# A change to a kernel

A Trainium2 kernel in Tile. Each change is traced through the code before it is run; then its result is given, and at the end why.

## The inputs

From the reference program:

~~~python
D_MODEL = 1024
BATCH = 1
SEQ = 1024
DEPTH = 1
DEC_BATCH = 8
DEC_SEQ = 1
PAST_LEN = 8192
PAGE_SIZE = 128
D_INNER_M = 2 * D_MODEL
P_M = 64
H_M = D_INNER_M // P_M
G_M = 4
HG_M = H_M // G_M
N_M = 128
CONV_M = D_INNER_M + 2 * G_M * N_M
H_G = 8
DK = 128
DV = 128
CONV_G = 2 * H_G * DK + H_G * DV
CONV_K = 4
CHUNK = 64
D_FF = ((8 * D_MODEL // 3 + 255) // 256) * 256
PLE_DIM = 256
DT_MIN = 0.001
DT_MAX = 0.1
EPS = 1e-6
IN_SIZES = (D_INNER_M, CONV_M, H_M, CONV_G, H_G * DV, H_G, H_G, 2 * D_MODEL)
N_IN = sum(IN_SIZES)
kernel_name = "hybrid_ssd_gdn_gated_merge_step"
_drawn_inputs = setup_inputs
def setup_inputs(seed: int = 0) -> dict:
    key = jax.random.key(seed)
    ks = iter(jax.random.split(key, 48))
    f32 = jnp.float32
    def nrm(shape, scale):
        return jax.random.normal(next(ks), shape, f32) * scale
    def gain(shape):
        return 1.0 + nrm(shape, 0.02)
    def dt_bias(shape):
        u = jax.random.uniform(next(ks), shape, f32)
        dt = jnp.exp(u * (math.log(DT_MAX) - math.log(DT_MIN)) + math.log(DT_MIN))
        return dt + jnp.log(-jnp.expm1(-dt))
    def a_log(shape):
        return jnp.log(jax.random.uniform(next(ks), shape, f32, 1.0, 16.0))
    L = DEPTH
    return {
        "x_prompt": nrm((BATCH, SEQ, D_MODEL), 1.0),
        "x_sample": nrm((DEC_BATCH, DEC_SEQ, D_MODEL), 1.0),
        "p_prompt": nrm((DEPTH, BATCH, SEQ, PLE_DIM), 1.0),
        "p_sample": nrm((DEPTH, DEC_BATCH, DEC_SEQ, PLE_DIM), 1.0),
        "state_ssm": nrm((DEPTH, DEC_BATCH, H_M, P_M, N_M), 0.1),
        "state_ssm_conv": nrm((DEPTH, DEC_BATCH, CONV_K - 1, CONV_M), 1.0),
        "state_gdn": nrm((DEPTH, DEC_BATCH, H_G, DK, DV), 0.1),
        "state_gdn_conv": nrm((DEPTH, DEC_BATCH, CONV_K - 1, CONV_G), 1.0),
        "norm_mix": gain((L, D_MODEL)),
        "w_in": nrm((L, D_MODEL, N_IN), D_MODEL ** -0.5),
        "ssm_conv_w": nrm((L, CONV_K, CONV_M), CONV_K ** -0.5),
        "ssm_conv_b": nrm((L, CONV_M), 0.01),
        "ssm_dt_bias": dt_bias((L, H_M)),
        "ssm_a_log": a_log((L, H_M)),
        "ssm_d": 1.0 + nrm((L, H_M), 0.1),
        "ssm_norm": gain((L, D_INNER_M)),
        "gdn_conv_w": nrm((L, CONV_K, CONV_G), CONV_K ** -0.5),
        "gdn_dt_bias": dt_bias((L, H_G)),
        "gdn_a_log": a_log((L, H_G)),
        "gdn_norm": gain((L, DV)),
        "w_branch_ssm": nrm((L, D_INNER_M, D_MODEL), D_INNER_M ** -0.5),
        "w_branch_gdn": nrm((L, H_G * DV, D_MODEL), (H_G * DV) ** -0.5),
        "w_out": nrm((L, D_MODEL, D_MODEL), D_MODEL ** -0.5),
        "norm_ffn": gain((L, D_MODEL)),
        "w_ffn_in": nrm((L, D_MODEL, 2 * D_FF), D_MODEL ** -0.5),
        "w_ffn_out": nrm((L, D_FF, D_MODEL), D_FF ** -0.5),
        "norm_pl": gain((L, D_MODEL)),
        "w_pl_gate": nrm((L, D_MODEL, D_MODEL), D_MODEL ** -0.5),
        "w_pl_proj": nrm((L, PLE_DIM, D_MODEL), PLE_DIM ** -0.5),
        "norm_final": gain((D_MODEL,)),
    }
def setup_inputs(seed=0):
    import zlib
    import numpy as np
    out = dict(_drawn_inputs(seed))
    spreads = {}
    factors = {'ssm_conv_b': 3.012,
     'ssm_norm': 5.667,
     'gdn_norm': 8.0,
     'norm_ffn': 4.778,
     'norm_pl': 8.0,
     'norm_final': 2.919}
    for name, (base, spread) in spreads.items():
        noise = np.random.default_rng([zlib.crc32(name.encode()), seed]).standard_normal(out[name].shape)
        drawn = base * np.exp(spread * noise) if base else spread * noise
        out[name] = __import__('jax').numpy.asarray(drawn.astype(out[name].dtype))
    for name, factor in factors.items():
        out[name] = (out[name] * factor).astype(out[name].dtype)
    return out
~~~

## The kernel

This version passes the check below. Parts that the changes do not touch are left out, as marked.

~~~python
from contextlib import ExitStack
import concourse.bass as bass
import concourse.tile as tile
from concourse import mybir
from concourse._compat import with_exitstack
from concourse.masks import make_identity
F32 = mybir.dt.float32
F32R = mybir.dt.float32r
AF = mybir.ActivationFunctionType
ALU = mybir.AluOpType
AX = mybir.AxisListType
PSUM = bass.MemoryType.PSUM
DRAM = bass.MemoryType.DRAM
P = 128
D = 1024
KD = 8
NP = 1024
NB = 8
NT = NP + NB
CHUNKS = ((0, 344), (344, 344), (688, 344))
PARTS = ((0, 384), (384, 384), (768, 264))
C = 128
NC = NP // C
EPS = 1e-6
# ... lines 25 to 42 left out
):
    nc = tc.nc
    V, S, G, TE = nc.vector, nc.scalar, nc.gpsimd, nc.tensor
    dma = nc.sync.dma_start
    w_in, w_branch_ssm, w_branch_gdn, w_out = w_in[0], w_branch_ssm[0], w_branch_gdn[0], w_out[0]
    w_ffn_in, w_ffn_out, w_pl_gate, w_pl_proj = w_ffn_in[0], w_ffn_out[0], w_pl_gate[0], w_pl_proj[0]
    cp = ctx.enter_context(tc.tile_pool(name="cp", bufs=1, reuse_waits="tile"))
    wp = ctx.enter_context(tc.tile_pool(name="wp", bufs=2, reuse_waits="tile"))
    slab = ctx.enter_context(tc.tile_pool(name="slab", bufs=1, reuse_waits="tile"))
    dr = ctx.enter_context(tc.tile_pool(name="dr", bufs=1, space=DRAM))
    pd = ctx.enter_context(tc.tile_pool(name="pd", bufs=3, space=PSUM))
    pt = ctx.enter_context(tc.tile_pool(name="pt", bufs=2, space=PSUM))
    py = ctx.enter_context(tc.tile_pool(name="py", bufs=2, space=PSUM))
    pz = ctx.enter_context(tc.tile_pool(name="pz", bufs=1, space=PSUM))
    def bc(ap, axis, shape):
        return ap.unsqueeze(axis).to_broadcast(shape)
    def mm(o, l, r, start=True, stop=True):
        TE.matmul(o, l, r, start=start, stop=stop)
    ident = cp.tile([P, P], F32, name="ident")
    make_identity(nc, ident)
    ones = cp.tile([P, P], F32, name="ones")
# ... lines 64 to 76 left out
    b_eps = bias_col(EPS, "b_eps")
    b_epsq = bias_col(128.0 * EPS, "b_epsq")
    gcols = cp.tile([P, 41], F32, name="gcols")
    cwm = cp.tile([P, 120], F32, name="cwm")
    cwg = cp.tile([P, 96], F32, name="cwg")
    G_MIX, G_FFN, G_PL, G_SSM, G_GDN = 0, 8, 16, 24, 40
    def const_cols(pool):
        r0 = pool.tile([41, P], F32, name="r0")
        for src, o, n in ((norm_mix, 0, 8), (norm_ffn, 8, 8), (norm_pl, 16, 8), (ssm_norm, 24, 16), (gdn_norm, 40, 1)):
            dma(r0[o : o + n, :], src[0].rearrange("(k p) -> k p", p=P))
        r1 = pool.tile([120, P], F32, name="r1")
# ... lines 88 to 90 left out
        r2 = pool.tile([96, P], F32, name="r2")
# ... lines 92 to 94 left out
            t = pt.tile([P, 512], F32, name="pt")
# ... lines 96 to 114 left out
    def dense(wt, acts, evac, chunks=CHUNKS):
        n = len(acts)
        for t0, tn in chunks:
            ps = pd.tile([P, 512], F32, name="pd")
            o = ps[:, :tn]
            for i, (ah, al) in enumerate(acts):
# ... lines 121 to 124 left out
                mm(o, wl, h, False, i == n - 1)
            evac(t0, tn, o)
    def hilo(h, l, src):
        S.copy(h, src)
        V.tensor_tensor(l, src, h.bitcast(F32), ALU.subtract)
# ... lines 130 to 134 left out
    G.memset(wsm, 0.0)
    with (
        tc.tile_pool(name="p0", bufs=1, side="right", reuse_waits="tile") as p0,
        tc.tile_pool(name="p0x", bufs=4, side="right", reuse_waits="tile") as p0x,
    ):
        gmix_bc = p0.tile([P, D], F32, name="gmix_bc")
        for tt in range(9):
            n = P if tt < 8 else NB
            xt = p0x.tile([P, D], F32, name="xt", bufs=9)
            dma(xt[:n], x_prompt[0, tt * P : tt * P + P, :] if tt < 8 else x_sample[:, 0, :])
            if tt == 0:
                dma(gmix_bc, norm_mix[0].partition_broadcast(P))
# ... lines 147 to 149 left out
            sq = p0x.tile([P, D], F32, name="sq")
            ss = p0x.tile([P, 1], F32, name="ss", bufs=9)
            S.activation(sq[:n], xt[:n], AF.Square, accum_out=ss[:n])
            sd = p0x.tile([P, 1], F32, name="sd", bufs=9)
            S.activation(sd[:n], ss[:n], AF.Sqrt, bias=b_eps[:n], scale=1.0 / D)
            rs = p0x.tile([P, 1], F32, name="rs", bufs=9)
            V.reciprocal(rs[:n], sd[:n])
            xn = p0x.tile([P, D], F32, name="xn")
            V.scalar_tensor_tensor(xn[:n], xt[:n], rs[:n], gmix_bc[:n], ALU.mult, ALU.mult)
            for q in range(2):
                t = pt.tile([P, 512], F32, name="pt")
                tv = t.rearrange("p (k c) -> p k c", k=4)
                for k in range(4):
                    kk = 4 * q + k
                    TE.transpose(tv[:, k, :n], xn[:n, kk * P : kk * P + P], ident[:n, :n])
# ... lines 165 to 170 left out
    acum_d = dr.tile([NR, NP], F32, name="acum_d")
    ea_d = dr.tile([NR, NP], F32, name="ea_d")
# ... lines 173 to 181 left out
    y_d = dr.tile([16, P, NP], F32, name="y_d")
    og_d = dr.tile([8, P, NP], F32, name="og_d")
# ... lines 184 to 186 left out
    kt_d = dr.tile([8, P, NP], F32, name="kt_d")
    vb_d = dr.tile([8, P, NC, P], F32, name="vb_d")
    bcd_d = dr.tile([2, 4, NB, P], F32, name="bcd_d")
    stA = ExitStack()
    ca_ = stA.enter_context(tc.tile_pool(name="ca_", bufs=1, reuse_waits="tile"))
# ... lines 192 to 198 left out
    dcol = ca_.tile([P, 16], F32, name="dcol")
    betab = ca_.tile([P, 8, 8], F32, name="betab")
    dtp = ca_.tile([P, 16, NB], F32, name="dtp")
    dcp = ca_.tile([P, 16, NB], F32, name="dcp")
    xdec = ca_.tile([P, 16, NB], F32, name="xdec")
    zdec = ca_.tile([P, 16, NB], F32, name="zdec")
    bdec = ca_.tile([P, 4, NB], F32, name="bdec")
    cdec = ca_.tile([P, 4, NB], F32, name="cdec")
    kqdec = ca_.tile([P, 8, 2, NB], F32, name="kqdec")
    vdec = ca_.tile([P, 8, NB], F32, name="vdec")
    fkb = ca_.tile([P, NC, 8], F32, name="fkb")
    fkg = ca_.tile([P, NC, 8], F32, name="fkg")
    ydec = [cp.tile([P, 4, NB], F32, name=f"ydec{g}") for g in range(4)]
    odec = cp.tile([P, 8, NB], F32, name="odec")
    pA = ExitStack()
    mgp = pA.enter_context(tc.tile_pool(name="mgp", bufs=2, reuse_waits="tile"))
    def raw_proj(col, dst):
        t = mgp.tile([P, NT], F32, name="mg")
        dense(load_w(w_in[:, col : col + P], 8), hacts, lambda t0, tn, o: S.copy(t[:, t0 : t0 + tn], o))
# ... lines 218 to 223 stand in the diff
        G.memset(bias, 0.0)
        G.memset(acol, 0.0)
        dma(bias[0:32], ssm_dt_bias.rearrange("o h -> h o"))
        dma(bias[R_A:NR], gdn_dt_bias.rearrange("o h -> h o"))
        dma(acol[0:32], ssm_a_log.rearrange("o h -> h o"))
        dma(acol[R_A:NR], gdn_a_log.rearrange("o h -> h o"))
        S.activation(acol, acol, AF.Exp)
        V.tensor_scalar(acol, acol, -1.0, None, ALU.mult)
# ... lines 232 to 234 left out
        def ev(t0, tn, o):
            S.activation(x1[:, t0 : t0 + tn], o[:NR], AF.Identity, bias=bias)
# ... lines 237 to 245 left out
        S.activation(ta, ta, AF.Exp, scale=-1.0)
        V.tensor_scalar(tb, ta, 2.0, None, ALU.add)
        V.reciprocal(tb, tb)
# ... lines 249 to 251 left out
        for k in (15, 13, 11, 9, 7, 5, 3):
            V.scalar_tensor_tensor(td, td, 1.0 / k, tb, ALU.add, ALU.mult)
        V.scalar_tensor_tensor(td, td, 1.0, ta, ALU.add, ALU.mult)
        V.tensor_scalar(x1, x1, 0.0, None, ALU.max)
        dtb = pr.tile([NR, NT], F32, name="dtb")
        V.scalar_tensor_tensor(dtb, td, 2.0, x1, ALU.mult, ALU.add)
# ... lines 258 to 263 left out
        for c in range(NC):
            V.tensor_tensor_scan(acum[:, c], one72, da[:, c * C : c * C + C], 0.0, ALU.mult, ALU.add)
        dma(acum_d.rearrange("r (c l) -> r c l", c=NC), acum)
        q1 = tb[:, :NP].rearrange("r (c l) -> r c l", c=NC)
        V.tensor_tensor(q1, acum[:, :, C - 1 : C].to_broadcast([NR, NC, C]), acum, ALU.subtract)
        S.activation(q1, q1, AF.Exp)
        ea = td[:, :NP]
# ... lines 271 to 274 left out
        S.activation(sm[:, 1], da[:, NP:NT], AF.Exp)
        V.tensor_copy(sm[:, 2], dtb[:, NP:NT])
        for j in range(3):
            dma(small_d[j].rearrange("(r c) -> r c", c=8), sm[:, j])
        dma(clast.rearrange("p r c -> p (r c)"), small_d[0].partition_broadcast(P))
        dma(decb.rearrange("p r c -> p (r c)"), small_d[1].partition_broadcast(P))
        dtb_bc = pr.tile([P, NR, 8], F32, name="dtb_bc")
        dma(dtb_bc.rearrange("p r c -> p (r c)"), small_d[2].partition_broadcast(P))
# ... lines 283 to 285 left out
        dma(d_bc, ssm_d[0].partition_broadcast(P))
        for hh in range(2):
            q = slice(64 * hh, 64 * hh + 64)
            V.tensor_copy(dcol[q], d_bc[q, hh::2])
            V.tensor_copy(dtp[q], dtb_bc[q, hh:32:2, :])
            V.tensor_copy(dcp[q], decb[q, hh:32:2, :])
        for src, dst in ((acum, colA), (dtb, colB), (q1, colQ)):
            for q in range(2):
                t = pt.tile([P, 512], F32, name="pt")
                tv = t[:, : 4 * NR].rearrange("p (c r) -> p c r", c=4)
                for c in range(4):
                    cc = 4 * q + c
                    a = src[:, cc] if src is not dtb else dtb[:, cc * C : cc * C + C]
                    TE.transpose(tv[:, c], a, ident[:NR, :NR])
                V.tensor_copy(dst[:, 4 * q : 4 * q + 4], tv)
# ... lines 301 to 309 stand in the diff
            self.name = name
            self.h = hist.tile([P, 24, 24], F32, name="h_" + name)
# ... lines 312 to 318 stand in the diff
                    TE.transpose(t[:, k * 24 : k * 24 + 24], st[:, k * P : k * P + P], ident[:24, :24])
                S.copy(self.h[:, 4 * q : 4 * q + 4], t[:, :96].rearrange("p (k s) -> p k s", k=4))
        def proj(self, t, col, out, dec):
            raw = conv.tile([P, RAWW], F32, name="raw")
            G.memset(raw[:, 0:3], 0.0)
            rd = raw[:, 3 + NP :].rearrange("p (b j) -> p b j", j=4)
            G.tensor_copy(rd[:, :, 0:3], self.h[:, t].rearrange("p (b j) -> p b j", j=3))
            def ev(t0, tn, o):
                n = min(tn, NP - t0)
                S.copy(raw[:, 3 + t0 : 3 + t0 + n], o[:, :n])
                if n < tn:
                    S.copy(rd[:, :, 3], o[:, n:])
            dense(load_w(w_in[:, col : col + P], 8), hacts, ev)
            G.tensor_copy(self.tail[:, t, 0:3], raw[:, NP : NP + 3])
            G.tensor_copy(self.tail[:, t, 3:].rearrange("p (b j) -> p b j", j=3), rd[:, :, 1:4])
            ca = conv.tile([P, CONVN], F32, name="ca", bufs=1)
            w = [self.cw[:, 24 * j + t : 24 * j + t + 1] for j in range(4)]
            if self.bias:
                V.tensor_scalar(ca, raw[:, 0:CONVN], w[0], self.cw[:, 96 + t : 97 + t], ALU.mult, ALU.add)
            else:
                V.tensor_scalar(ca, raw[:, 0:CONVN], w[0], None, ALU.mult)
            for j in range(1, 4):
                V.scalar_tensor_tensor(ca, raw[:, j : j + CONVN], w[j], ca, ALU.mult, ALU.add)
            S.activation(out, ca[:, :NP], AF.Silu)
            S.activation(dec, ca[:, 3 + NP :: 4], AF.Silu)
        def states(self, pool):
            for q in range(6):
# ... lines 346 to 357 stand in the diff
            S.activation(out[:, t0 : t0 + n], o[:, :n], func)
            if n < tn:
                S.activation(dec, o[:, n:], func)
        dense(load_w(w_in[:, col : col + P], 8), hacts, ev)
    with (
# ... lines 363 to 368 stand in the diff
            dma(kt_d[h], kq[:, 0])
            gdnc.proj(h, COL_Q + h * P, kq[:, 1], kqdec[:, h, 1])
            ss = g2.tile([P, 2, NC], F32, name="ss")
            for i in range(2):
                for q in range(2):
                    c4 = slice(4 * q, 4 * q + 4)
                    t = pt.tile([P, 512], F32, name="pt")
                    for c in range(4):
                        cs = (4 * q + c) * C
                        TE.transpose(t[:, c * C : c * C + C], kq[:, i, cs : cs + C], ident)
                    tv = t.rearrange("p (c d) -> p c d", c=4)
                    if i == 0:
                        ktok = g2.tile([P, 4, P], F32, name="ktok")
                        S.copy(ktok, tv)
                        dma(ktok_d[h, :, c4], ktok)
                    sq = g2.tile([P, 4, P], F32, name="sq")
                    S.activation(sq, tv, AF.Square)
                    V.tensor_reduce(ss[:, i, c4], sq, AX.X, ALU.add)
            v = g1.tile([P, NP], F32, name="vt")
            gdnc.proj(16 + h, COL_V + h * P, v, vdec[:, h])
            for q in range(2):
                c4 = slice(4 * q, 4 * q + 4)
                t = pt.tile([P, 512], F32, name="pt")
                for c in range(4):
                    cs = (4 * q + c) * C
                    TE.transpose(t[:, c * C : c * C + C], v[:, cs : cs + C], ident)
                vb = g2.tile([P, 4, P], F32, name="vb")
                V.tensor_tensor(
                    vb, t.rearrange("p (c d) -> p c d", c=4), bc(colB[:, c4, R_B + h], 2, [P, 4, P]), ALU.mult
                )
                dma(vb_d[h, :, c4], vb)
            S.activation(ss[:, 0], ss[:, 0], AF.Sqrt, bias=b_eps)
            S.activation(ss[:, 1], ss[:, 1], AF.Sqrt, bias=b_epsq, scale=128.0)
            V.reciprocal(ss, ss)
# ... lines 403 to 406 left out
            t = pt.tile([P, 512], F32, name="pt")
            TE.transpose(t[:16, :P], cols.rearrange("p i c -> p (i c)"), ident)
# ... lines 409 to 411 left out
            bb = g1.tile([P, 2, NC, C], F32, name="bb")
            dma(bb.rearrange("p i c l -> p (i c l)"), rk_d[h].rearrange("r l -> (r l)").partition_broadcast(P))
            gb = g2.tile([P, NC, C], F32, name="gb")
            dma(gb.rearrange("p c l -> p (c l)"), acum_d[R_A + h].partition_broadcast(P))
# ... lines 416 to 418 left out
            V.tensor_tensor(qn, qn, bb[:, 1], ALU.mult)
            V.tensor_tensor(qg, qg, qn, ALU.mult)
            dma(qg_d[h], qg)
            G.affine_select(
                gb, gb, pattern=[[0, NC], [1, C]], compare_op=ALU.is_ge, fill=-1e30, base=0, channel_multiplier=-1
            )
            G.affine_select(
                bb[:, 0], bb[:, 0], pattern=[[0, NC], [1, C]], compare_op=ALU.is_gt, fill=0.0, base=0,
                channel_multiplier=-1,
            )
            for c in range(NC):
                S.activation(gb[:, c], gb[:, c], AF.Exp, bias=ncolA[:, c, R_A + h : R_A + h + 1])
            at = g2.tile([P, NC, 2, C], F32, name="at")
            for q in range(4):
                t = py.tile([P, 512], F32, name="py")
                tv = t.rearrange("p (c i l) -> p c i l", c=2, i=2)
                for c in range(2):
                    cs = (2 * q + c) * C
                    mm(tv[:, c], kq[:, 0, cs : cs + C], kq[:, :, cs : cs + C])
                for c in range(2):
                    cc = 2 * q + c
                    V.scalar_tensor_tensor(
                        at[:, cc], tv[:, c], rkc[:, h, cc : cc + 1], bc(gb[:, cc], 1, [P, 2, C]), ALU.mult, ALU.mult
                    )
            V.tensor_tensor(at[:, :, 0], at[:, :, 0], bb[:, 0], ALU.mult)
            dma(at_d[h], at[:, :, 0])
            dma(qk_d[h], at[:, :, 1])
        def solve(b4):
            blk = g1.tile([P, 32, 32], F32, name="blk")
# ... lines 448 to 454 left out
            xs = g1.tile([P, 32, 32], F32, name="xs")
            tmp = g1.tile([P, 31, 31], F32, name="stmp")
            G.memset(xs, 0.0)
            G.memset(xs.rearrange("p c j -> p (c j)")[:, 0 : 1024 : 33], 1.0)
            for i in range(1, 32):
                V.tensor_tensor(
                    tmp[:, :i, :i], xs[:, :i, :i], bc(blk[:, :i, i], 1, [P, i, i]), ALU.mult
                )
                V.tensor_reduce(xs[:, :i, i], tmp[:, :i, :i], AX.X, ALU.add)
            dma(e_d[4 * b4 : 4 * b4 + 4].rearrange("h b c j i -> (h b c) j i"), xs)
            G.tensor_copy(blk, xs.rearrange("p c j -> p j c"))
            dma(dd_d[4 * b4 : 4 * b4 + 4].rearrange("h b c j i -> (h b c) j i"), blk)
# ... lines 467 to 479 stand in the diff
        tc.tile_pool(name="s1", bufs=1, reuse_waits="tile") as s1,
    ):
        def ssm_conv_group(g):
            Bt = sa.tile([P, NP], F32, name="Bt")
            ssmc.proj(16 + g, COL_B + g * P, Bt, bdec[:, g])
            Ct = sa.tile([P, NP], F32, name="Ct")
# ... lines 486 to 492 stand in the diff
        def ssd(g, Bt, Ct, X):
            st = None
            h0 = 8 * g
            for c in range(NC):
                cs = slice(c * C, c * C + C)
                ab = sw.tile([P, 8, C], F32, name="ab")
                dma(ab, acum_d[h0 : h0 + 8, cs].partition_broadcast(P))
                G.affine_select(
                    ab, ab, pattern=[[0, 8], [1, C]], compare_op=ALU.is_ge, fill=-1e30, base=0, channel_multiplier=-1
                )
                for h in range(8):
                    S.activation(ab[:, h], ab[:, h], AF.Exp, bias=ncolA[:, c, h0 + h : h0 + h + 1])
                t = pt.tile([P, 512], F32, name="pt")
                for i in range(4):
                    TE.transpose(t[:, i * P : i * P + P], X[i][:, cs], ident)
                tv = t.rearrange("p (h q) -> p h q", h=8)
                xdt = sw.tile([P, 8, 64], F32, name="xdt")
                V.tensor_tensor(xdt, tv, bc(colB[:, c, h0 : h0 + 8], 2, [P, 8, 64]), ALU.mult)
                xdd = sw.tile([P, 8, 64], F32, name="xdd")
                G.tensor_tensor(xdd, xdt, bc(colQ[:, c, h0 : h0 + 8], 2, [P, 8, 64]), ALU.mult)
                t = pt.tile([P, 512], F32, name="pt")
                mm(t[:, 0:C], Bt[:, cs], Ct[:, cs])
                TE.transpose(t[:, C : 2 * C], Bt[:, cs], ident)
                bt = sw.tile([P, C], F32, name="btok")
                S.copy(bt, t[:, C : 2 * C])
                V.tensor_tensor(ab, ab, bc(t[:, 0:C], 1, [P, 8, C]), ALU.mult)
                yd = py.tile([P, 512], F32, name="py")
                for h in range(8):
                    hh, i = h % 2, h // 2
                    mm(yd[64 * hh : 64 * hh + 64, i * C : i * C + C], xdt[:, h], ab[:, h])
                if c > 0:
                    yo = py.tile([P, 512], F32, name="py")
                    for i in range(4):
                        mm(yo[:, i * C : i * C + C], st[:, i * P : i * P + P], Ct[:, cs])
                    eb = sw.tile([P, 4, C], F32, name="eb")
                    for hh in range(2):
                        dma(eb[64 * hh : 64 * hh + 64], ea_d[h0 + hh : h0 + 8 : 2, cs].partition_broadcast(64))
# ... lines 530 to 536 stand in the diff
                    G.tensor_tensor(
                        sn.rearrange("p (h q) -> p h q", h=8), st.rearrange("p (h q) -> p h q", h=8),
                        bc(clast[:, h0 : h0 + 8, c], 2, [P, 8, 64]), ALU.mult,
                    )
                    V.tensor_tensor(sn, sn, ps, ALU.add)
                st = sn
                for i in range(4):
                    V.scalar_tensor_tensor(
                        X[i][:, cs], X[i][:, cs], dcol[:, 4 * g + i : 4 * g + i + 1],
                        yd[:, i * C : i * C + C], ALU.mult, ALU.add,
                    )
                    if c > 0:
                        G.tensor_tensor(X[i][:, cs], X[i][:, cs], eb[:, i], ALU.add)
# ... lines 550 to 556 stand in the diff
            sqs = s1.tile([P, NP], F32, name="sqs")
            for i in range(4):
                z = sa.tile([P, NP], F32, name="zt")
                gate_proj(COL_Z + (4 * g + i) * P, z, zdec[:, 4 * g + i], AF.Silu)
                V.tensor_tensor(X[i], X[i], z, ALU.mult)
                if i == 0:
                    S.activation(sqs, X[i], AF.Square)
                else:
                    S.activation(z, X[i], AF.Square)
                    G.tensor_tensor(sqs, sqs, z, ALU.add)
            t = pt.tile([P, 512], F32, name="pt")
            for c in range(NC):
                mm(t[:NC, :P], oneh[:, c], sqs[:, c * C : c * C + C], c == 0, c == NC - 1)
            rr = s1.tile([NC, P], F32, name="srr")
            S.activation(rr, t[:NC, :P], AF.Sqrt, bias=b_eps[:NC], scale=1.0 / 512)
            V.reciprocal(rr, rr)
            dma(rn_d[g], rr)
            rb = s1.tile([P, NP], F32, name="srb")
            dma(rb, rn_d[g].rearrange("c l -> (c l)").partition_broadcast(P))
            for i in range(4):
                V.scalar_tensor_tensor(X[i], X[i], gain(G_SSM, 4 * g + i), rb, ALU.mult, ALU.mult)
# ... lines 578 to 592 stand in the diff
    def load_split(dst, src, dec, k):
        t = mgp.tile([P, NT], F32, name="mg")
        dma(t[:, :NP], src)
        G.tensor_copy(t[:, NP:], dec)
        hilo(dst[:, 0, k], dst[:, 1, k], t)
    def load_y(q):
        yq = slab.tile([P, 2, 4, NT], F32R, name=f"y{q}", tag=f"sA{q % 2}")
        for k in range(4):
            load_split(yq, y_d[4 * q + k], ydec[q][:, k], k)
        return [(yq[:, 0, k], yq[:, 1, k]) for k in range(4)]
    def ssm_branch(q, acts):
        for f in range(8):
            def ev(t0, tn, o):
                a = acc[:, f, t0 : t0 + tn]
                if q == 0:
                    S.copy(a, o)
                else:
                    V.tensor_tensor(a, a, o, ALU.add)
            dense(load_w(w_branch_ssm[512 * q : 512 * q + 512, f * P : f * P + P], 4), acts, ev)
    with (
        tc.tile_pool(name="gr2", bufs=2, reuse_waits="tile") as r2,
        tc.tile_pool(name="gr1", bufs=1, reuse_waits="tile") as r1,
    ):
        EB = [r1.tile([P, 4, P], F32, name=f"EB{i}") for i in range(3)]
        DB = [r1.tile([P, 4, P], F32, name=f"DB{i}") for i in range(2)]
        MT = [r1.tile([P, 4, P], F32, name=f"MT{i}") for i in range(2)]
        for t in EB + DB + MT:
            G.memset(t, 0.0)
# ... lines 621 to 623 left out
        def unit(b4, c):
            hs = slice(4 * b4, 4 * b4 + 4)
            eb, db = EB[(2 * c + b4) % 3], DB[b4]
            def load(src, name):
                t = r2.tile([P, 4, P], F32, name=name, bufs=3 if name == "kg" else 2)
                dma(t, src[hs, :, c].rearrange("h p l -> p h l"))
                return t
            at = load(at_d, "at2")
            for b in range(4):
                r = slice(32 * b, 32 * b + 32)
                dma(eb[r, :, r], e_d[hs, b, c].rearrange("h j i -> j h i"))
                dma(db[r, :, r], dd_d[hs, b, c].rearrange("h j i -> j h i"))
                G.memset(at[r, :, r], 0.0)
            kg, qg, qk, vb = load(ktok_d, "kg"), load(qg_d, "qg2"), load(qk_d, "qk2"), load(vb_d, "vb2")
            kt = r2.tile([P, 4, C], F32, name="kt2")
            if c > 0:
                dma(kt, kt_d[hs, :, c * C : c * C + C].rearrange("h d l -> d h l"))
            G.tensor_tensor(kg, kg, bc(fkg[:, c, hs], 2, [P, 4, P]), ALU.mult)
            mt = MT[b4]
            t = quad(pt.tile([P, 512], F32, name="pt"))
# ... lines 644 to 649 stand in the diff
                src = eb if i0 == 32 else U
                t = quad(pt.tile([P, 512], F32, name="pt"))
# ... lines 652 to 657 stand in the diff
                for h in range(4):
                    mm(ks[:, h], kt[:, h], s[:, h])
# ... lines 660 to 670 stand in the diff
            s2 = r2.tile([P, 4, P], F32, name="gs", bufs=4)
            if c == 0:
                V.tensor_copy(s2, up)
            else:
# ... lines 675 to 680 stand in the diff
                    mm(po[:, h], qg[:, h], s[:, h], True, False)
                mm(po[:, h], qk[:, h], vn[:, h], c == 0, True)
            on = r2.tile([P, 4, P], F32, name="on")
            S.activation(on, po, AF.Square)
            so = r2.tile([P, 4], F32, name="oss")
            V.tensor_reduce(so, on, AX.X, ALU.add)
# ... lines 687 to 692 stand in the diff
            S.activation(on, t, AF.Copy, scale=gain(G_GDN, 0))
# ... lines 694 to 756 stand in the diff
            G.memset(t.bitcast(F32), 0.0)
        qkb = r1.tile([P, 8, NB], F32, name="qkb")
        def gdn_dec_start():
            kqv = kqdec.rearrange("p h i b -> p (h i) b")
            rs = norm_small(kqv, 16, 1, 1.0)
            V.tensor_tensor(kqv, kqv, rs, ALU.mult)
            V.tensor_scalar(kqdec[:, :, 1], kqdec[:, :, 1], 128.0 ** -0.5, None, ALU.mult)
            qkp = r1.tile([P, 8, NB], F32, name="qkp")
            V.tensor_tensor(qkp, kqdec[:, :, 0], kqdec[:, :, 1], ALU.mult)
            t = pt.tile([P, 512], F32, name="pt")
            mm(t[:, : 8 * NB], ones, qkp.rearrange("p h b -> p (h b)"))
            V.tensor_copy(qkb.rearrange("p h b -> p (h b)"), t[:, : 8 * NB])
        def gdn_dec(h):
# ... lines 770 to 776 stand in the diff
                    bb = 4 * q + b
                    mm(t[:, 2 * bb : 2 * bb + 2], s[:, b], kqdec[:, h, :, bb])
            y = r1.tile([P, 2, NB], F32, name="dy")
            V.tensor_tensor(
                y, t[:, : 2 * NB].rearrange("p (b i) -> p i b", i=2), bc(decg[:, h], 1, [P, 2, NB]), ALU.mult
            )
            de = r1.tile([P, NB], F32, name="dde")
            V.tensor_tensor(de, vdec[:, h], y[:, 0], ALU.subtract)
            V.tensor_tensor(de, de, betab[:, h], ALU.mult)
            V.tensor_tensor(y[:, 0], qkb[:, h], de, ALU.mult)
            V.tensor_tensor(odec[:, h], y[:, 0], y[:, 1], ALU.add)
            t = pt.tile([P, 512], F32, name="pt")
            TE.transpose(t[:NB, 0:P], kqdec[:, h, 0], ident)
            TE.transpose(t[:NB, P : 2 * P], de, ident)
            k3, d3 = kk[h % 2], dd[h % 2]
            for dst, src, lo in ((k3, t[:NB, 0:P], 64), (d3, t[:NB, P : 2 * P], 32)):
                S.copy(dst[0:8], src)
                S.copy(dst[96 - lo : 104 - lo], src)
                V.tensor_tensor(dst[lo : lo + 8], src, dst[0:8].bitcast(F32), ALU.subtract)
# ... lines 796 to 802 stand in the diff
                G.tensor_tensor(s, s, bc(decg[:, h, bs], 2, [P, 4, P]), ALU.mult)
                t = py.tile([P, 512], F32, name="py")
                mm(t, k3, vbd.rearrange("r b e -> r (b e)"))
                V.tensor_tensor(s, s, t.rearrange("p (b e) -> p b e", b=4), ALU.add)
                S.dma_start(o_gdn_s[0, bs, h].rearrange("b d e -> d b e"), s)
        def gdn_dec_end():
            rs = norm_small(odec, 8, 1, 1.0 / 128)
# ... lines 810 to 835 stand in the diff
    slb = ctx.enter_context(tc.tile_pool(name="slb", bufs=8, reuse_waits="tile"))
    b2 = ctx.enter_context(tc.tile_pool(name="b2", bufs=2, reuse_waits="tile"))
    def part_tile(name, dt=F32R):
        return slb.tile([P, 2, NT], dt, name=name, tag="parts")
    def load_o(dst, k):
        t = b2.tile([P, NT], F32, name="lt")
        dma(t[:, :NP], og_d[k])
        G.tensor_copy(t[:, NP:], odec[:, k])
# ... lines 844 to 852 left out
    for tt in range(9):
# ... lines 854 to 856 left out
        t = pt.tile([P, 512], F32, name="pt")
        for k in range(2):
            TE.transpose(t[:, k * P : k * P + n], pr_[:n, k * P : k * P + P], ident[:n, :n])
            ts = slice(tt * P, tt * P + n)
# ... lines 861 to 868 left out
    for f in range(8):
        pe_ = b2.tile([P, NT], F32, name="pe", tag="xf")
        dense(
            load_w(w_pl_proj[:, f * P : f * P + P], 2), pacts,
            lambda t0, tn, o: S.copy(pe_[:, t0 : t0 + tn], o),
        )
        dma(pe_d[f], pe_)
    def gain_split(dst, src, g):
        h, l = dst
        S.activation(h, src, AF.Copy, scale=g)
        V.scalar_tensor_tensor(l, src, g, h.bitcast(F32), ALU.mult, ALU.subtract)
    macts = []
    x2 = acc
    for f in range(8):
# ... lines 883 to 892 left out
        V.tensor_tensor(sg, sg, sm_, ALU.add)
# ... lines 894 to 897 left out
        fs = slice(f * P, f * P + P)
        dma(xf[:, 0:8], x_prompt[0, :, fs].rearrange("(t p) d -> p t d", p=P))
        dma(xf[:NB, 8], x_sample[:, 0, fs])
        for q in range(3):
            t = pt.tile([P, 512], F32, name="pt")
            n = 4 if q < 2 else 1
            w = P if q < 2 else NB
            for k in range(n):
                TE.transpose(t[:, k * P : k * P + w], xf[:w, 4 * q + k], ident[:w, :w])
            S.copy(x2[:, f, 512 * q : 512 * q + n * w], t[:, : n * w])
    h2acts, _ = half_slabs("h2")
    def normed(dst, g, f, sqs, rb, t0, tn):
        ts = slice(t0, t0 + tn)
# ... lines 911 to 914 left out
        sq = b2.tile([P, NT], F32, name="sqt", tag="lt")
        S.activation(sq[:, :tn], x2[:, f, ts], AF.Square)
        if f < 7:
            G.tensor_tensor(sqs[:, ts], sqs[:, ts], sq[:, :tn], ALU.add)
            return
        t = pt.tile([P, 512], F32, name="pt")
        mm(t[:, :tn], ones, sqs[:, ts], True, False)
        mm(t[:, :tn], ones, sq[:, :tn], False, True)
        S.activation(rb[:, ts], t[:, :tn], AF.Sqrt, bias=b_eps, scale=1.0 / D)
        V.reciprocal(rb[:, ts], rb[:, ts])
# ... lines 925 to 976 left out
    h3acts, _ = half_slabs("h3")
# ... lines 978 to 990 left out
    def final(tt):
# ... lines 992 to 996 left out
        for q in range(2):
            t = pt.tile([P, 512], F32, name="pt") if q == 0 else py.tile([P, 512], F32, name="py")
# ... lines 999 to 1001 left out
            sq = b2.tile([P, 512], F32, name="fsq", tag="sg")
# ... lines 1003 to 1055 left out
~~~

## The check

Each version is built for the chip and then run in the instruction-level simulator with its race detector on. The run must end, and the outputs must be finite and agree with the reference within bounds. A version can fail by a data race, a semaphore race, a deadlock, NaN or inf, wrong values, a read of memory that it has not written, or a refusal by the build. The simulator fills memory that was never written with NaN and refuses most reads of bytes that still belong to an earlier tile. Tile gives a tile its slot at its first write; tiles of one tag take their slots in the order in which the code first writes them, while other ready work may be reordered; a deadlock over slots is found when the kernel is built.

## Change 1, to the kernel above

~~~diff
--- before.py
+++ after.py
@@ -218,6 +218,9 @@
         dma(dst, t)
     def mgate(j):
         raw_proj(COL_M + j * P, sg_d[j])
+    pC = ExitStack()
+    hist = pC.enter_context(tc.tile_pool(name="hist", bufs=1, side="right", reuse_waits="tile"))
+    conv = pC.enter_context(tc.tile_pool(name="conv", bufs=2, side="right", reuse_waits="tile"))
     with tc.tile_pool(name="pr", bufs=1, side="right", reuse_waits="tile") as pr:
         bias = pr.tile([NR, 1], F32, name="rbias")
         acol = pr.tile([NR, 1], F32, name="racol")
@@ -301,9 +304,6 @@
         V.tensor_scalar(ncolA, colA, -1.0, None, ALU.mult)
         S.activation(colKB, colA[:, :, R_A:NR], AF.Exp)
         V.tensor_tensor(colKB, colKB, colB[:, :, R_B : R_B + 8], ALU.mult)
-    pC = ExitStack()
-    hist_g = pC.enter_context(tc.tile_pool(name="hist_g", bufs=1, reuse_waits="tile"))
-    conv = pC.enter_context(tc.tile_pool(name="conv", bufs=2, reuse_waits="tile"))
     class Branch:
         def __init__(self, hist, name, state, cw, has_bias, out_p, out_s):
             self.cw, self.bias, self.out_p, self.out_s = cw, has_bias, out_p, out_s
@@ -312,7 +312,7 @@
             self.tail = hist.tile([P, 24, 27], F32, name="t_" + name)
             src = state[0].rearrange("b j c -> (b j) c")
             for q in range(6):
-                st = conv.tile([24, 512], F32, name="cst")
+                st = conv.tile([24, 512], F32, name="cst", bufs=1)
                 dma(st, src[:, q * 512 : q * 512 + 512])
                 t = pt.tile([P, 512], F32, name="pt")
                 for k in range(4):
@@ -346,12 +346,11 @@
                 t = pt.tile([P, 512], F32, name="pt")
                 for k in range(4):
                     TE.transpose(t[:27, k * P : k * P + P], self.tail[:, 4 * q + k], ident)
-                st = pool.tile([27, 512], F32, name="cso", tag="cst")
+                st = pool.tile([27, 512], F32, name="cso", tag="cst", bufs=1)
                 S.copy(st, t[:27])
                 cs = slice(q * 512, q * 512 + 512)
                 dma(self.out_p[0, 0, :, cs], st[0:3])
                 dma(self.out_s[0].rearrange("b j c -> (b j) c")[:, cs], st[3:])
-    gdnc = Branch(hist_g, "g", state_gdn_conv, cwg, False, o_gdnc_p, o_gdnc_s)
     def gate_proj(col, out, dec, func):
         def ev(t0, tn, o):
             n = min(tn, NP - t0)
@@ -363,6 +362,7 @@
         tc.tile_pool(name="gk2", bufs=2, reuse_waits="tile") as g2,
         tc.tile_pool(name="gk1", bufs=1, reuse_waits="tile") as g1,
     ):
+        gdnc = Branch(g1, "g", state_gdn_conv, cwg, False, o_gdnc_p, o_gdnc_s)
         def gdn_keys(h):
             kq = g2.tile([P, 2, NP], F32, name="kq")
             gdnc.proj(8 + h, COL_K + h * P, kq[:, 0], kqdec[:, h, 0])
@@ -467,13 +467,74 @@
         for h in range(8):
             gdn_keys(h)
             if h == 1:
-                ssmc = Branch(hist_g, "m", state_ssm_conv, cwm, True, o_ssmc_p, o_ssmc_s)
+                ssmc = Branch(hist, "m", state_ssm_conv, cwm, True, o_ssmc_p, o_ssmc_s)
             if h == 5:
                 solve(0)
         solve(1)
+        gdnc.states(conv)
         rv = rkc.rearrange("p h c -> p c h")
         V.tensor_tensor(fkb, colKB, rv, ALU.mult)
         V.tensor_tensor(fkg, colQ[:, :, R_A:NR], rv, ALU.mult)
+    pD = ExitStack()
+    dp = pD.enter_context(tc.tile_pool(name="dp", bufs=1, reuse_waits="tile"))
+    def norm_small(t, n, group, scale):
+        sq = dp.tile([P, n, NB], F32, name=f"dsq{n}")
+        V.tensor_tensor(sq, t, t, ALU.mult)
+        ps = pt.tile([P, 512], F32, name="pt")
+        mm(ps[:, : n * NB], ones, sq.rearrange("p t b -> p (t b)"))
+        rs = dp.tile([P, n // group, NB], F32, name=f"drs{n}_{group}")
+        if group == 1:
+            S.activation(
+                rs, ps[:, : n * NB].rearrange("p (t b) -> p t b", b=NB), AF.Sqrt, bias=b_eps, scale=scale
+            )
+        else:
+            V.tensor_reduce(
+                rs, ps[:, : n * NB].rearrange("p (g t b) -> p g b t", t=group, b=NB), AX.X, ALU.add
+            )
+            S.activation(rs, rs, AF.Sqrt, bias=b_eps, scale=scale)
+        V.reciprocal(rs, rs)
+        return rs
+    xdtd = dp.tile([P, 16, NB], F32, name="xdtd")
+    def ssm_dec_start(g):
+        gs = slice(4 * g, 4 * g + 4)
+        V.tensor_tensor(xdtd[:, gs], xdec[:, gs], dtp[:, gs], ALU.mult)
+        t = pt.tile([P, 512], F32, name="pt")
+        for i, src in enumerate((bdec, cdec)):
+            TE.transpose(t[:NB, i * P : i * P + P], src[:, g], ident)
+        btd = dp.tile([NB, 2, P], F32, name="btd")
+        S.copy(btd.rearrange("b i n -> b (i n)"), t[:NB, : 2 * P])
+        S.dma_start(bcd_d[:, g].rearrange("i b n -> b i n"), btd)
+    bcs = {}
+    def ssm_dec(i):
+        g, half, pair = i // 8, (i // 4) % 2, 4 * (i // 8) + i % 4
+        bs = slice(4 * half, 4 * half + 4)
+        if i % 4 == 0:
+            for j in range(2):
+                bcs[j] = dp.tile([P, 4, P], F32, name=f"bc{j}")
+                S.dma_start(bcs[j], bcd_d[j, g, bs].partition_broadcast(P))
+        hp = slice(2 * pair, 2 * pair + 2)
+        s = dp.tile([P, 4, P], F32, name="sd", bufs=3)
+        S.dma_start(s, state_ssm[0, bs, hp].rearrange("b a q n -> (a q) b n"))
+        G.tensor_tensor(s, s, bc(dcp[:, pair, bs], 2, [P, 4, P]), ALU.mult)
+        for b in range(4):
+            bb = 4 * half + b
+            V.scalar_tensor_tensor(
+                s[:, b], bcs[0][:, b], xdtd[:, pair, bb : bb + 1], s[:, b], ALU.mult, ALU.add
+            )
+        S.dma_start(o_ssm_s[0, bs, hp].rearrange("b a q n -> (a q) b n"), s)
+        t = dp.tile([P, 4, P], F32, name="sdt")
+        G.tensor_tensor(t, s, bcs[1], ALU.mult)
+        V.tensor_reduce(ydec[g][:, i % 4, bs], t, AX.X, ALU.add)
+    def ssm_dec_end(g):
+        y, gs = ydec[g], slice(4 * g, 4 * g + 4)
+        t = dp.tile([P, 4, NB], F32, name="ydt")
+        V.tensor_tensor(t, xdec[:, gs], bc(dcol[:, gs], 2, [P, 4, NB]), ALU.mult)
+        V.tensor_tensor(y, y, t, ALU.add)
+        V.tensor_tensor(y, y, zdec[:, gs], ALU.mult)
+        rs = norm_small(y, 4, 4, 1.0 / 512)
+        V.tensor_tensor(y, y, rs.to_broadcast([P, 4, NB]), ALU.mult)
+        gc = gcols[:, G_SSM + 4 * g : G_SSM + 4 * g + 4]
+        V.tensor_tensor(y, y, bc(gc, 2, [P, 4, NB]), ALU.mult)
     with (
         tc.tile_pool(name="sa", bufs=2, reuse_waits="tile") as sa,
         tc.tile_pool(name="sw", bufs=2, reuse_waits="tile") as sw,
@@ -486,7 +547,7 @@
             ssmc.proj(20 + g, COL_C + g * P, Ct, cdec[:, g])
             X = []
             for i in range(4):
-                xt = sa.tile([P, NP], F32, name="Xt", bufs=6)
+                xt = sa.tile([P, NP], F32, name="Xt", bufs=5)
                 ssmc.proj(4 * g + i, COL_X + (4 * g + i) * P, xt, xdec[:, 4 * g + i])
                 X.append(xt)
             return Bt, Ct, X
@@ -530,7 +591,7 @@
                     V.tensor_tensor(eb, eb, yo.rearrange("p (i l) -> p i l", i=4), ALU.mult)
                 ps = pz.tile([P, 512], F32, name="pz")
                 mm(ps, bt, xdd.rearrange("p h q -> p (h q)"))
-                sn = sw.tile([P, 512], F32, name="st", bufs=3)
+                sn = sw.tile([P, 512], F32, name="st")
                 if c == 0:
                     S.copy(sn, ps)
                 else:
@@ -550,7 +611,7 @@
             t = pt.tile([P, 512], F32, name="pt")
             for i in range(4):
                 TE.transpose(t[:, i * P : i * P + P], st[:, i * P : i * P + P], ident)
-            so = s1.tile([P, 4, P], F32, name="so")
+            so = dp.tile([P, 4, P], F32, name="so", tag="sdt")
             S.copy(so.rearrange("p i n -> p (i n)"), t)
             dma(o_ssm_p[0, 0, h0 : h0 + 8].rearrange("(i a) q n -> (a q) i n", a=2), so)
         def ssm_gate(g, X):
@@ -578,15 +639,17 @@
                 dma(y_d[4 * g + i], X[i])
         for g in range(4):
             Bt, Ct, X = ssm_conv_group(g)
-            if g == 0:
-                gdnc.states(conv)
             if g == 3:
                 ssmc.states(conv)
+            ssm_dec_start(g)
             ssd(g, Bt, Ct, X)
             for j in range(3 * g, 3 * g + 3):
                 if j >= NM0:
                     mgate(j)
+            for i in range(8):
+                ssm_dec(8 * g + i)
             ssm_gate(g, X)
+            ssm_dec_end(g)
     pC.close()
     sx = ctx.enter_context(tc.tile_pool(name="sx", bufs=1, side="right", reuse_waits="tile"))
     acc = sx.tile([P, KD, NT], F32, name="acc")
@@ -644,6 +707,7 @@
             for h in range(4):
                 mm(t[:, h, 0:96], at[:, h], db[:, h, 0:96])
             S.copy(mt[:, :, 0:96], t[:, :, 0:96])
+            yield 1
             U = r2.tile([P, 4, P], F32, name="U", bufs=3)
             G.tensor_copy(U[:, :, 0:32], eb[:, :, 0:32])
             for i0 in (32, 64, 96):
@@ -652,6 +716,7 @@
                 for h in range(4):
                     mm(t[:, h, i0:], mt[:, h], src[:, h, i0:])
                 V.tensor_tensor(U[:, :, i0:], t[:, :, i0:], eb[:, :, i0:], ALU.add)
+                yield 1
             s = state[b4]
             if c > 0:
                 ks = quad(py.tile([P, 512], F32, name="py"))
@@ -660,11 +725,13 @@
                 r = r2.tile([P, 4, P], F32, name="res", tag="on")
                 V.tensor_tensor(r, ks, bc(fkb[:, c, hs], 2, [P, 4, P]), ALU.mult)
                 V.tensor_tensor(vb, vb, r, ALU.subtract)
+                yield 1
             vp = quad(py.tile([P, 512], F32, name="py"))
             for h in range(4):
                 mm(vp[:, h], U[:, h], vb[:, h])
             vn = r2.tile([P, 4, P], F32, name="vn")
             S.copy(vn, vp)
+            yield 1
             up = quad(py.tile([P, 512], F32, name="py"))
             for h in range(4):
                 mm(up[:, h], kg[:, h], vn[:, h])
@@ -675,6 +742,7 @@
                 G.tensor_tensor(s2, s, bc(clast[:, R_A + 4 * b4 : R_A + 4 * b4 + 4, c], 2, [P, 4, P]), ALU.mult)
                 V.tensor_tensor(s2, s2, up, ALU.add)
             state[b4] = s2
+            yield 1
             po = quad(pz.tile([P, 512], F32, name="pz"))
             for h in range(4):
                 if c > 0:
@@ -687,6 +755,7 @@
             S.activation(so, so, AF.Sqrt, bias=b_eps, scale=1.0 / 128)
             V.reciprocal(so, so)
             V.tensor_tensor(on, po, bc(so, 2, [P, 4, P]), ALU.mult)
+            yield 1
             t = quad(pt.tile([P, 512], F32, name="pt"))
             for h in range(4):
                 TE.transpose(t[:, h], on[:, h], ident)
@@ -694,63 +763,6 @@
             dma(og_d[hs, :, c * C : c * C + C].rearrange("h p l -> p h l"), on)
             if c == NC - 1:
                 dma(o_gdn_p[0, 0, hs].rearrange("h d e -> d h e"), s2)
-        def norm_small(t, n, group, scale):
-            sq = r1.tile([P, n, NB], F32, name=f"dsq{n}")
-            V.tensor_tensor(sq, t, t, ALU.mult)
-            ps = pt.tile([P, 512], F32, name="pt")
-            mm(ps[:, : n * NB], ones, sq.rearrange("p t b -> p (t b)"))
-            rs = r1.tile([P, n // group, NB], F32, name=f"drs{n}_{group}")
-            if group == 1:
-                S.activation(
-                    rs, ps[:, : n * NB].rearrange("p (t b) -> p t b", b=NB), AF.Sqrt, bias=b_eps, scale=scale
-                )
-            else:
-                V.tensor_reduce(
-                    rs, ps[:, : n * NB].rearrange("p (g t b) -> p g b t", t=group, b=NB), AX.X, ALU.add
-                )
-                S.activation(rs, rs, AF.Sqrt, bias=b_eps, scale=scale)
-            V.reciprocal(rs, rs)
-            return rs
-        xdtd = r1.tile([P, 16, NB], F32, name="xdtd")
-        V.tensor_tensor(xdtd, xdec, dtp, ALU.mult)
-        for i, src in enumerate((bdec, cdec)):
-            t = pt.tile([P, 512], F32, name="pt")
-            for g in range(4):
-                TE.transpose(t[:NB, g * P : g * P + P], src[:, g], ident)
-            btd = r2.tile([NB, 4, P], F32, name="btd", tag="sdt")
-            S.copy(btd.rearrange("b g n -> b (g n)"), t[:NB])
-            dma(bcd_d[i].rearrange("g b n -> b g n"), btd)
-        bcs = {}
-        def ssm_dec(i):
-            g, half, pair = i // 8, (i // 4) % 2, 4 * (i // 8) + i % 4
-            bs = slice(4 * half, 4 * half + 4)
-            if i % 4 == 0:
-                for j in range(2):
-                    bcs[j] = r1.tile([P, 4, P], F32, name=f"bc{j}")
-                    S.dma_start(bcs[j], bcd_d[j, g, bs].partition_broadcast(P))
-            hp = slice(2 * pair, 2 * pair + 2)
-            s = r2.tile([P, 4, P], F32, name="sd", bufs=3)
-            S.dma_start(s, state_ssm[0, bs, hp].rearrange("b a q n -> (a q) b n"))
-            G.tensor_tensor(s, s, bc(dcp[:, pair, bs], 2, [P, 4, P]), ALU.mult)
-            for b in range(4):
-                bb = 4 * half + b
-                V.scalar_tensor_tensor(
-                    s[:, b], bcs[0][:, b], xdtd[:, pair, bb : bb + 1], s[:, b], ALU.mult, ALU.add
-                )
-            S.dma_start(o_ssm_s[0, bs, hp].rearrange("b a q n -> (a q) b n"), s)
-            t = r2.tile([P, 4, P], F32, name="sdt")
-            G.tensor_tensor(t, s, bcs[1], ALU.mult)
-            V.tensor_reduce(ydec[g][:, i % 4, bs], t, AX.X, ALU.add)
-        def ssm_dec_end(g):
-            y, gs = ydec[g], slice(4 * g, 4 * g + 4)
-            t = r1.tile([P, 4, NB], F32, name="ydt")
-            V.tensor_tensor(t, xdec[:, gs], bc(dcol[:, gs], 2, [P, 4, NB]), ALU.mult)
-            V.tensor_tensor(y, y, t, ALU.add)
-            V.tensor_tensor(y, y, zdec[:, gs], ALU.mult)
-            rs = norm_small(y, 4, 4, 1.0 / 512)
-            V.tensor_tensor(y, y, rs.to_broadcast([P, 4, NB]), ALU.mult)
-            gc = gcols[:, G_SSM + 4 * g : G_SSM + 4 * g + 4]
-            V.tensor_tensor(y, y, bc(gc, 2, [P, 4, NB]), ALU.mult)
         kk = [r1.tile([72, P], F32R, name=f"kk{i}") for i in range(2)]
         dd = [r1.tile([72, P], F32R, name=f"dd{i}") for i in range(2)]
         for t in kk + dd:
@@ -770,7 +782,7 @@
             ss = []
             t = pt.tile([P, 512], F32, name="pt")
             for q in range(2):
-                s = r2.tile([P, 4, P], F32, name="sd", bufs=3)
+                s = dp.tile([P, 4, P], F32, name="sd", bufs=3)
                 ss.append(s)
                 S.dma_start(s, state_gdn[0, 4 * q : 4 * q + 4, h].rearrange("b d e -> d b e"))
                 for b in range(4):
@@ -796,7 +808,7 @@
             for q in range(2):
                 s = ss[q]
                 bs = slice(4 * q, 4 * q + 4)
-                vbd = r2.tile([72, 4, P], F32R, name="vbd", tag="sdt")
+                vbd = dp.tile([72, 4, P], F32R, name="vbd", tag="sdt")
                 V.tensor_tensor(
                     vbd, bc(d3.bitcast(F32), 1, [72, 4, P]), bc(m72[:, bs], 2, [72, 4, P]), ALU.mult
                 )
@@ -810,26 +822,27 @@
             V.tensor_tensor(odec, odec, rs, ALU.mult)
             V.tensor_scalar(odec, odec, gain(G_GDN, 0), None, ALU.mult)
         for c in range(NC):
-            unit(0, c)
-            unit(1, c)
+            pair = [unit(0, c), unit(1, c)]
+            while pair:
+                pair = [u for u in pair if next(u, 0)]
+            if c == 0:
+                gdn_dec_start()
+            else:
+                gdn_dec(c - 1)
             if c < 4:
                 for i in range(2):
                     raw_proj(COL_G + (2 * c + i) * P, gate_d[2 * c + i])
                 mgate(12 + c)
-                for i in range(8):
-                    ssm_dec(8 * c + i)
-                ssm_dec_end(c)
             elif c < 7:
-                if c == 4:
-                    gdn_dec_start()
-                for h in range(3 * c - 12, min(3 * c - 9, 8)):
-                    gdn_dec(h)
                 if c == 4:
                     yacts = load_y(0)
                 ynext = load_y(c - 3)
                 ssm_branch(c - 4, yacts)
                 yacts = ynext
-        gdn_dec_end()
+            if c == 6:
+                gdn_dec(7)
+                gdn_dec_end()
+    pD.close()
     pA.close()
     stA.close()
     nrm = ctx.enter_context(tc.tile_pool(name="nrm", bufs=1, reuse_waits="tile"))
~~~

### Trace

1. The hunks in order.
 - `hist` and `conv` move ahead of `pr`, with `side="right"`. The old `hist_g`/`conv` pair goes.
 - Tag `cst` becomes `bufs=1` in both `Branch.__init__` and `states`.
 - `gdnc` is built in `g1`, `ssmc` in `hist`. `gdnc.states(conv)` moves inside the `gk1` block.
 - New pool `dp` (`pD`) holds `norm_small`, `xdtd`, `ssm_dec_start`, `ssm_dec` and `ssm_dec_end`.
 - `Xt` drops from 6 to 5 slots and `st` from 3 to 2. `so` joins `dp` tag `sdt`.
 - SSM decode now runs in the group loop.
 - `unit` gains yields. `sd` and `vbd` move to `dp`.
 - The `c` loop interleaves the two units and re-spreads `gdn_dec` over `c`. `gdn_dec_end` moves inside the loop.

2. Pool nesting. On the right, `p0`/`p0x` close first; then `hist`, `conv` and `pr` open, and `pr` closes first. `pC.close()` comes before `sx` opens on the right. On the left the stack is `ca_`, `mgp`, `gk2`/`gk1` (closed), `dp`, `sa`/`sw`/`s1` (closed), `gr2`/`gr1` (closed), followed by `pD.close()`, `pA.close()`, `stA.close()`. Both sides are last in, first out. The whole space total cannot be formed from the printed lines.

3. Lifetime of `gdnc`. `h_g` and `t_g` live in `g1`. Their last reader is `gdnc.states(conv)`, which stands inside the `with` before `rv = ...`, so the tail is still allocated there. In `cst` with one slot, each `st` is written, transposed or sent out, and released before the next `q`; only one is live at a time.

4. Slots in `ssd` with `st` at two. At c=1, `sn` takes the second slot while `st` (c=0) is read by `yo` and the decay product. At c=2, `sn` needs the c=0 slot, whose readers all belong to c=1. At c=7 the final `st` is held for the four transposes alone. Nothing waits on itself. For `Xt`, four tiles of group g are live and end at `dma(y_d[4 * g + i], X[i])` in `ssm_gate`, before group g+1 writes its second X. Five is enough.

5. Are the SSM decode inputs ready? For g=0, `ssm_conv_group(0)` writes `bdec[:, 0]`, `cdec[:, 0]` and `xdec[:, 0:4]`; `dtp` and `dcp` come from the `pr` block. `ssm_dec_start(0)` writes `xdtd[:, 0:4]` and `bcd_d[:, 0]`, and `ssm_dec(0)` reads back `bcd_d[j, 0, bs]`, a tracked DRAM tile. `btd` is [8, 2, 128], and `t[:NB, : 2 * P]` covers exactly the two transposes. `ssm_dec(0..7)` uses pairs 0 to 3 and both halves, filling `ydec[0]`. `ssm_dec_end(0)` reads `zdec[:, 0:4]`, written by `ssm_gate(0, X)` on the line before. For g=3, `i` runs 24 to 31, pairs 12 to 15. `xdtd` is read only in its own group's columns. All are written before being read.

6. Tag `sdt` in `dp`, one slot: `t` in `ssm_dec`, `so`, and `vbd` later. Each one is consumed before the next first write in code order. `sd` has three slots, and `gdn_dec` holds two at once (`ss`). That closes with one to spare.

7. The generators. `next(u, 0)` gives 1 at each yield and 0 at exhaustion, so both units finish for every `c`. Across yields each unit holds `kg`, `qg`, `qk`, `vb`, `kt`, `U`, `vn` and later `on`: two live against two or three slots. For `gs`, the two old states and two new ones are live together before `po`, against `bufs=4`. For c+1, the new write needs the c-1 state, whose `po` readers have been issued. `po` in `pz` (one bank) is written and last read by `V.tensor_tensor(on, po, ...)` before the following yield, so unit 1's `po` follows it. `ks`, `vp`, `up` and the `pt` tiles each end inside one segment too. `EB[(2 * c + b4) % 3]` gives 0,1 then 2,0, distinct within a pair. `DB` and `MT` are per `b4`. No cycle appears.

8. The decode heads, run by hand.
 - c=0: `gdn_dec_start()`. It needs `kqdec`, written by `gdn_keys`.
 - c=1: `gdn_dec(0)`. c=2: head 1. c=3: head 2. c=4: head 3. c=5: head 4.
 - c=6: `gdn_dec(5)` through the `else`, then under `if c == 6:` come `gdn_dec(7)` and `gdn_dec_end()`.
 - c=7: `gdn_dec(6)`.
 At the call of `gdn_dec_end`, heads 0 to 5 and 7 are done and head 6 is not.

9. Does `gdn_dec_end` need head 6? It runs `rs = norm_small(odec, 8, 1, 1.0 / 128)`, whose first line is `V.tensor_tensor(sq, t, t, ALU.mult)` over all of [P, 8, NB], head 6 included. The only printed writer of `odec[:, h]` ahead of that read is `V.tensor_tensor(odec[:, h], y[:, 0], y[:, 1], ALU.add)` in `gdn_dec(h)`. No printed memset touches `odec`; whether an omitted line does cannot be seen. `odec` belongs to `cp`, a pool open from the start with one slot per name, so no earlier tile should have filled those bytes. Could scheduling place head 6's write first? No: it comes later in the program than the read, and the dependency tracking keeps the overlapping write after that read. The read therefore meets 8 columns of never-written memory per partition.

10. What follows. Those columns hold NaN, so if the read were tolerated `sq`, the `ones` product, `rs` and `odec[:, 6]` would become NaN. At c=7 `gdn_dec(6)` overwrites `odec[:, 6]` with the raw value, which never gets `rs` or the `G_GDN` gain. Had the read been tolerated, the decode rows would still be wrong. The old code called `gdn_dec_end()` after the loop, with all eight heads done.

11. Remaining places. `kk[h % 2]` at c=6 serves heads 5 and 7 back to back in buffer 1; the tracked write-after-read orders them. `load_y(0)` at c=4 reads `ydec`, complete since the group loop.

12. Weighing. The nesting, slots and new SSM order close. One fault is certain on every schedule: `gdn_dec_end()` at c=6 reads `odec[:, 6]` before `gdn_dec(6)` at c=7 writes it. The forecast is a read of never-written memory, met first. The NaN it would yield if tolerated is the nearest alternative label, and wrong values for head 6 lie behind that.

Verdict before the run: it reads memory that it has not written, or goes out of bounds (chance of passing: 3 in 100).

### Result

The version read memory that it had not written, or went out of bounds.

~~~text
RuntimeError: Attempt to read data for sbuf tensor odec_420 (id: 99) accessed memory that's partially uninitialized
~~~

## Trying a fix

Steps 8 to 10 found it: the message's `odec_420`, "partially uninitialized", is `odec` with `odec[:, 6]` unwritten when `gdn_dec_end()` runs at `c == 6`. Heads 6 and 7 and then the end must all fall at `c == NC - 1`, so the condition alone needs changing.

~~~diff
--- before.py
+++ after.py
@@ -840,5 +840,5 @@
                 ssm_branch(c - 4, yacts)
                 yacts = ynext
-            if c == 6:
+            if c == NC - 1:
                 gdn_dec(7)
                 gdn_dec_end()
~~~

With `NC` equal to 8, the `else` arm runs heads 0 to 6 at c from 1 to 7, and c=7 adds head 7 before `gdn_dec_end()`. All eight columns of `odec` are then written before `norm_small` reads them, and `pD` is still open. No tile or byte is added; heads 6 and 7 use different `kk` and `dd` buffers. What remains is a race or wrong value that the early stop hid, which looks unlikely. Chance of passing: 88 in 100.

The patched version passed the check.

The run confirms that the patched version reads `odec` only after its writes; it was not run on a chip. The patch cures the fault, adding no synchronisation. It gives up head 7 and the close in trip 6: both move to the last trip. "must all fall at `c == NC - 1`" is too strong: calling `gdn_dec(6)` ahead of the close at c=6, and not again, would also satisfy the order.

## Why change 1 failed

The rule comes from the code: a whole-tile read such as this `V.tensor_tensor` needs every column's writer ahead of it in program order, because dependency tracking orders the accesses as written and cannot bring a later write forward. Before the change the call after the loop protected these lines.

A chip would be harmed too, though not run: head 6 would be written raw after normalisation, without `rs` or the `G_GDN` gain, and `load_o` copies it on. The sums over `ones` are per column, so the other heads would stand.

The trace in hindsight. Steps 8 and 9 decided it, and both hold. Step 3 is wrong on one point that changes nothing: `gdnc.states(conv)` reads only `self.tail`, so the last reader of `h_g` is `gdnc.proj`, which also runs inside the `with`. Step 9 rested partly on left-out lines, since a memset of `odec` there could not be excluded; the first result settles that none covered head 6. The pass of the patched version, which leaves the nesting, slots and yields as they were, settles the space total that step 2 left open. In the patched version the overwrite of step 10 is gone, and heads 5 and 7 of step 11 no longer follow each other directly, since head 6 comes between them.

To carry over. When per-item calls are re-spread over loop trips, or the closing call moves inside the loop, list by hand which items are done when it runs, and check that none runs afterwards.
